# A change to a kernel

A Trainium2 kernel in Tile for eight cores. Each change is traced through the code before it is run; then its result is given, and at the end why.

## The inputs

From the reference program:

~~~python
D_MODEL = 1024
BATCH = 1
SEQ = 512
DEPTH = 1
N_Q_HEADS = 16
N_KV_HEADS = 2
HEAD_DIM = 64
Q_PER_KV = N_Q_HEADS // N_KV_HEADS
WINDOW = 128
BLOCK = 128
ROPE_THETA = 500000.0
ROPE_DIM = HEAD_DIM // 4
ATTN_W = N_Q_HEADS * HEAD_DIM
KV_W = N_KV_HEADS * HEAD_DIM
CONV_CH = D_MODEL
CONV_WIDTH = 31
D_FF = 2816
PLE_DIM = 256
EPS = 1e-6
NEG_INF = -1e30
SPLIT_SIZES = (ATTN_W, KV_W, KV_W, 2 * CONV_CH, 2 * D_MODEL)
D_IN = sum(SPLIT_SIZES)
kernel_name = "hybrid_swa_sink_conformer_conv_macaron_ple"
_drawn_inputs = setup_float32
def setup_float32(seed: int = 0) -> dict:
    key = jax.random.key(0)
    ks = jax.random.split(key, 32)
    def nrm(k, shape, scale):
        return jax.random.normal(k, shape, jnp.float32) * scale
    def gain(k, shape):
        return 1.0 + 0.05 * jax.random.normal(k, shape, jnp.float32)
    L = DEPTH
    return {
        "x": nrm(ks[0], (BATCH, SEQ, D_MODEL), 1.0),
        "p": nrm(ks[1], (DEPTH, BATCH, SEQ, PLE_DIM), 1.0),
        "ffn1_norm": gain(ks[2], (L, D_MODEL)),
        "ffn1_wgu": nrm(ks[3], (L, D_MODEL, 2 * D_FF), D_MODEL ** -0.5),
        "ffn1_wdown": nrm(ks[4], (L, D_FF, D_MODEL), D_FF ** -0.5),
        "mix_norm": gain(ks[5], (L, D_MODEL)),
        "w_in": nrm(ks[6], (L, D_MODEL, D_IN), D_MODEL ** -0.5),
        "q_norm": gain(ks[7], (L, HEAD_DIM)),
        "k_norm": gain(ks[8], (L, HEAD_DIM)),
        "sinks": nrm(ks[9], (L, N_Q_HEADS), 0.5),
        "attn_proj": nrm(ks[10], (L, ATTN_W, D_MODEL), ATTN_W ** -0.5),
        "dw_w": nrm(ks[11], (L, CONV_WIDTH, CONV_CH), CONV_WIDTH ** -0.5),
        "dw_b": nrm(ks[12], (L, CONV_CH), 0.02),
        "conv_ln_g": gain(ks[13], (L, CONV_CH)),
        "conv_ln_b": nrm(ks[14], (L, CONV_CH), 0.02),
        "conv_proj": nrm(ks[15], (L, CONV_CH, D_MODEL), CONV_CH ** -0.5),
        "w_out": nrm(ks[16], (L, D_MODEL, D_MODEL), D_MODEL ** -0.5),
        "ffn2_norm": gain(ks[17], (L, D_MODEL)),
        "ffn2_wgu": nrm(ks[18], (L, D_MODEL, 2 * D_FF), D_MODEL ** -0.5),
        "ffn2_wdown": nrm(ks[19], (L, D_FF, D_MODEL), D_FF ** -0.5),
        "ple_proj": nrm(ks[20], (L, PLE_DIM, D_MODEL), PLE_DIM ** -0.5),
        "ple_norm": gain(ks[21], (L, D_MODEL)),
        "ple_gate_norm": gain(ks[22], (L, D_MODEL)),
        "ple_gate_w": nrm(ks[23], (L, D_MODEL, D_MODEL), D_MODEL ** -0.5),
    }
def setup_float32(seed=0):
    import zlib
    import numpy as np
    out = dict(_drawn_inputs(seed))
    spreads = {}
    factors = {'ffn1_norm': 2.785,
     'mix_norm': 2.999,
     'q_norm': 8.0,
     'k_norm': 8.0,
     'sinks': 59.437,
     'dw_b': 4.876,
     'conv_ln_g': 3.26,
     'conv_ln_b': 8.0,
     'ffn2_norm': 3.318,
     'ple_gate_norm': 53.808,
     'ple_norm': 8.0}
    for name, (base, spread) in spreads.items():
        noise = np.random.default_rng([zlib.crc32(name.encode()), seed]).standard_normal(out[name].shape)
        drawn = base * np.exp(spread * noise) if base else spread * noise
        out[name] = __import__('jax').numpy.asarray(drawn.astype(out[name].dtype))
    for name, factor in factors.items():
        out[name] = (out[name] * factor).astype(out[name].dtype)
    return out
def setup_inputs():
    return {k: jnp.asarray(v).astype(jnp.bfloat16) for k, v in setup_float32(0).items()}
~~~

## The kernel

This version passes the check below. Parts that the changes do not touch are left out, as marked.

~~~python
import ml_dtypes
import numpy as np
import concourse.bass as bass
from concourse import mybir
BF = mybir.dt.bfloat16
F32 = mybir.dt.float32
FH = mybir.dt.float16
I32 = mybir.dt.int32
AF = mybir.ActivationFunctionType
OP = mybir.AluOpType
AX = mybir.AxisListType
NCORE = 8
S = 512
D = 1024
KB = 8
FF = 2816
FS = FF // NCORE
MB = [128, 128, 96]
NCH = 2
CT = S // NCH
TS = CT // NCORE
# ... lines 22 to 28 stand in the diff
        "ffn1_wdown": (None, AW, None),
        "ffn2_wdown": (None, AW, None),
        "dw_w": (None, None, AW),
        "dw_b": (None, AW),
        "sinks": (None, AW),
    }
def _consts():
    q = np.arange(128)[:, None]
# ... lines 37 to 43 left out
    ang = np.arange(S, dtype=np.float32)[:, None] * inv[None, :].astype(np.float32)
# ... lines 45 to 53 left out
def kernel(tc, ins, outs):
    nc = tc.nc
    out = outs[0]
    V, A, P, T = nc.vector, nc.scalar, nc.gpsimd, nc.tensor
# ... lines 58 to 61 left out
    with (
        tc.sbuf_pool(name="wts", bufs=1) as W,
        tc.sbuf_pool(name="act", bufs=1) as X,
        tc.sbuf_pool(name="tmp", bufs=1) as Y,
        tc.psum_pool(name="pmm", bufs=4) as PM,
        tc.psum_pool(name="psm", bufs=1) as PS,
        tc.psum_pool(name="ptr", bufs=2) as PT,
    ):
        def rx(name, shape, dt=FH):
            return [X.tile(shape, dt, name=f"{name}{h}") for h in range(NCH)]
# ... lines 72 to 75 left out
        r2 = [X.tile([128, NCORE, KB * TS], FH, name="r2_0")]
        r2h = [X.tile([128, NCORE, KB * TS // 2], FH, name=f"r2h{i}") for i in range(2)]
# ... lines 78 to 80 left out
        with tc.collective(replica_groups=[list(range(NCORE))], shared_outs=shared, sems=5 * NCH + 5) as cc:
# ... lines 82 to 86 left out
            def a2a(dst, src):
                exch(dst, src, rearrange="R p S f -> S p R f")
            def ag(dst, src):
                exch(dst, src, repeat="R p f -> S p R f")
# ... lines 91 to 95 left out
            xw = X.tile([128, KB, D], BF, name="xw")
            xs = xw[:, 0:4, :]
            xnT = xw[:, 4:8, :].rearrange("p a (b s) -> p (a b) s", s=S).bitcast(FH)
            xo = X.tile([NCH * TS, D], BF, name="xo", tag="xoer")
            pown = X.tile([NCH * TS, 256], BF, name="pown")
# ... lines 101 to 105 left out
            wou = W.tile([128, KB, D], BF, name="wou")
            wgu2 = wgu1
            wd2 = wd1
            wpp = W.tile([128, 2, D], BF, name="wpp")
            wgt = xw
            warm = W.tile([128, 1], F32, name="warm")
            V.memset(warm[:], 0.0)
            A.activation(warm[:], warm[:], AF.Tanh)
# ... lines 114 to 120 stand in the diff
                for _ in range(n):
                    T.matmul(wp[:], wz[:, 0:128], wz[:, 0:256], start=True, stop=True)
            warmup(NWARM)
            sy = nc.sync
            xr = ins["x"][0].rearrange("(t p) f -> p t f", p=128)
            for t in range(2):
                sy.dma_start(out=xs[:, t, :], in_=xr[:, t, :])
            pid = sy.partition_id()
            nrow = 0
            vrow = {}
            for nm, n in (("dw_b", 1), ("mix_norm", 8), ("ffn2_norm", 8), ("ple_gate_norm", 8),
                          ("ple_norm", 8), ("conv_ln_g", 8), ("conv_ln_b", 8)):
                P.dma_start(out=vecs[nrow:nrow + n, :], in_=ins[nm][0, :].rearrange("(k p) -> k p", p=128))
# ... lines 134 to 137 left out
            P.dma_start(out=dww[:], in_=ins["dw_w"][0, :, :])
            P.dma_start(out=cb[:, 128:640], in_=cb_d[:, 128:640])
            P.dma_start(out=cs[:].rearrange("p a b c -> p (a b c)"), in_=cs_d[:, :])
            for i, nm in enumerate(("q_norm", "q_norm", "k_norm")):
                P.dma_start(out=g3b[:, i, :], in_=ins[nm][0, :].partition_broadcast(128))
            P.dma_start(out=snk[:], in_=ins["sinks"][0, :].partition_broadcast(128))
# ... lines 144 to 166 left out
            for h in range(NCH):
                sy.dma_start(out=xo[h * TS:(h + 1) * TS, :], in_=ins["x"][0, bass.ds(pid * TS + h * CT, TS), :])
                sy.dma_start(out=pown[h * TS:(h + 1) * TS, :], in_=ins["p"][0, 0, bass.ds(pid * TS + h * CT, TS), :])
            vin = ins["w_in"][0].rearrange("(k p) f -> p k f", p=128)
            pk = pid // 4
            for c0, src0, n in ((0, pid * 128, 128), (128, pk * 64 + 1024, 64), (192, pk * 64 + 1152, 64),
                                (256, pid * 128 + 1280, 128), (384, pid * 128 + 2304, 128),
                                (512, pid * 256 + 3328, 256)):
                sy.dma_start(out=wmx[:, :, c0:c0 + n], in_=vin[:, :, bass.ds(src0, n)])
# ... lines 176 to 179 left out
            identh = W.tile([128, 128], FH, name="identh")
            V.tensor_copy(identh[:], ident)
            ones = W.tile([128, 128], BF, name="ones")
            P.memset(ones[:], 1.0 / D)
            rmean = ones
            onef = W.tile([3, 128], BF, name="onef")
            P.memset(onef[:], 1.0)
            epsf = W.tile([3, 64], BF, name="epsf")
            P.dma_start(out=epsf[:], in_=eps_d[:, :])
            v1p = PT.tile([128, 8], BF, name="v1p", tag="tr")
            T.transpose(v1p[:], v1[:], ident[0:8, 0:8])
# ... lines 191 to 194 left out
            diag = W.tile([128, NPE[0], 128], BF, name="diag")
            def consts2():
                vt_p = PT.tile([128, 2, 128], BF, name="vt_p", tag="tr")
                T.transpose(vt_p[:, 0, 0:vec_rows], vecs[0:vec_rows, :], ident[0:vec_rows, 0:vec_rows])
                T.transpose(vt_p[:, 1, 0:31], dww[:], ident[0:31, 0:31])
                V.tensor_copy(vt[:], vt_p[:, 0, 0:vec_rows])
                V.tensor_scalar(wdv[:], vt_p[:, 1, 0:31], 0.5, None, OP.mult)
                for j0 in range(0, NPE[0], 8):
                    j1 = min(NPE[0], j0 + 8)
                    P.tensor_tensor(
                        diag[:, j0:j1, :],
                        ident.unsqueeze(1).to_broadcast([128, j1 - j0, 128]),
                        wdv[:, j0:j1].unsqueeze(2).to_broadcast([128, j1 - j0, 128]), OP.mult)
            idf4 = W.tile([128, 128], FH, name="idf4")
# ... lines 209 to 211 left out
            def bc(v, n):
                return v.unsqueeze(2).to_broadcast([128, v.shape[1], n])
# ... lines 214 to 216 left out
            def consts3():
                V.tensor_scalar(idf4[:], identh[:], 4.0, None, OP.mult)
                V.tensor_scalar(gq[:], vec("ple_gate_norm"), 0.25, None, OP.mult)
                V.tensor_copy(snf[:], snk[:].unsqueeze(2).to_broadcast([128, 2, 2]))
                V.tensor_scalar(nsnf[:], snf[:], -1.0, None, OP.mult)
                V.tensor_scalar(g3[:, 0:2, :], g3b[:, 0:2, :], 0.125, None, OP.mult)
                V.tensor_copy(g3[:, 2, :], g3b[:, 2, :])
            ub = X.tile([128, 30 + S], BF, name="ub")
# ... lines 225 to 232 stand in the diff
                    for f in fill:
                        f()
                        break
                y = Y.tile([128, n], F32, name="yy", tag="yy" + tag)
                a = Y.tile([128, n], F32, name="aa", tag="aa" + tag)
                t = Y.tile([128, n], F32, name="tt", tag="tt" + tag)
                V.tensor_scalar(y[:].bitcast(I32), ms.bitcast(I32), -0.5, float(0x5F3759DF), OP.mult, OP.add)
# ... lines 240 to 244 left out
                V.tensor_scalar(a[:], t[:], 0.37524651, -1.25158828, OP.mult, OP.add)
# ... lines 246 to 249 left out
                V.scalar_tensor_tensor(y[:], a[:], 1.87634259, y[:], OP.add, OP.mult)
                return y
            def addeps(ss, n, scale, tag):
                ms = Y.tile([128, n], F32, name="ms", tag="ms" + tag)
                V.tensor_scalar(ms[:], ss, scale, EPS, OP.mult, OP.add)
                return ms[:]
            def sumsq(sq, n, tag="sm"):
                pn = (PT if tag == "tr" else PS).tile([128, n], F32, name="pn", tag=tag)
                T.matmul(pn[:], onef[:], epsf[:, 0:n], start=True, stop=False)
                for k in range(KB):
                    T.matmul(pn[:], ones[:], sq[:, k, :], start=False, stop=(k == KB - 1))
                return pn[:]
# ... lines 262 to 271 stand in the diff
                    (eng or P).tensor_tensor(xg[:], self.xT, bc(vec(self.nm), n), OP.mult)
                    return self
                def mm(self, tag="sm"):
                    self.pn = sumsq(self.q, self.n, tag)
                    return self
                def rs(self, fill=()):
                    self.r = rsq(self.pn, self.n, f"r{self.n}", fill)
                    self.rb = self.r[:].unsqueeze(1).to_broadcast([128, KB, self.n])
                    return self
                def out(self, outt):
                    V.tensor_tensor(outt, self.xg[:], self.rb, OP.mult)
                def send(self, dst):
                    hs = Y.tile([128, KB * TS], FH, name="hs", tag="hs")
                    self.out(hs[:].rearrange("p (t k) -> p k t", k=KB))
                    ag(dst, hs)
            xres = X.tile([128, NCH, KB, TS], F32, name="xres")
            xnd = {}
            def prepN(h):
                ss = Y.tile([128, 3], F32, name="ss", tag="ss")
                jk = [Y.tile([128, D], BF, name="jk", tag="k2", bufs=4) for _ in range(2)]
                A.activation(jk[0][:], xs[:, 2 * h, :], AF.Square, accum_out=ss[:, 0:1])
                x1 = xs[:, 2 * h + 1, :]
                V.scalar_tensor_tensor(jk[1][:, 0:544], x1[:, 0:544], 1.0, x1[:, 0:544], OP.mult, OP.mult, accum_out=ss[:, 1:2])
                A.activation(jk[1][:, 544:D], x1[:, 544:D], AF.Square, accum_out=ss[:, 2:3])
                V.tensor_tensor(ss[:, 1:2], ss[:, 1:2], ss[:, 2:3], OP.add)
                rs = rsq(addeps(ss[:, 0:2], 2, 1.0 / D, "p"), 2, "p")
                for i in range(2):
                    dg = Y.tile([128, 128], FH, name="dgx", tag="dgx", bufs=2)
                    V.tensor_scalar(dg[:], identh[:], rs[:, i:i + 1], None, OP.mult)
                    xnd[2 * h + i] = dg
            def prepT(t):
                o = xnT[:, :, 128 * t:128 * t + 128]
                pts = []
                for j in range(2):
                    pt = PM.tile([128, 4, 128], F32, name="pt", tag="mm")
                    for k in range(4):
                        T.matmul(pt[:, k, :], xs[:, t, 512 * j + 128 * k:512 * j + 128 * k + 128], xnd[t][:], start=True, stop=True)
                    pts.append(pt)
                V.tensor_tensor(o[:, 0:4], pts[0][:], bc(vt1[:, 0:4], 128), OP.mult)
                last = 3 if t % 2 == 0 else 4
                for k in range(last):
                    A.activation(o[:, 4 + k], pts[1][:, k], AF.Copy, scale=vt1[:, 4 + k:5 + k])
                return lambda: V.tensor_scalar(o[:, 7], pts[1][:, 3], vt1[:, 7:8], None, OP.mult)
            def prep_own():
                pt = PT.tile([128, KB, NCH * TS], BF, name="pto", tag="tr")
                for k in range(KB):
                    T.transpose(pt[:, k, :], xo[:, 128 * k:128 * k + 128], ident[0:NCH * TS, 0:NCH * TS])
                A.copy(xres[:].rearrange("p h k t -> p k h t"), pt[:].rearrange("p k (h t) -> p k h t", h=NCH))
# ... lines 320 to 323 left out
            def gu(key, wgu, rhs, i, mid=None, defer=False):
                if i == 0:
                    ats[key] = Y.tile([128, 3, CT], FH, name="at", tag="at", bufs=2)
                at, m = ats[key], MB[i]
                pgs = [PM.tile([128, CT], F32, name="pg", tag="mm") for _ in range(2)]
                th = Y.tile([128, CT], F32, name="th", tag="th", bufs=3)
                for o in range(2):
                    for k in range(KB):
                        c = o * FS + i * 128
                        mm = T.matmul(pgs[o][0:m, :], wgu[:, k, c:c + m], rhs(k), start=(k == 0), stop=(k == KB - 1))
                        firsts.setdefault(key, mm)
                    if o == 0:
                        A.activation(th[0:m, :], pgs[0][0:m, :], AF.Tanh, scale=0.5)
                        if mid is not None:
                            mid()
                post = [lambda: V.scalar_tensor_tensor(th[0:m, :], th[0:m, :], 1.0, pgs[0][0:m, :], OP.add, OP.mult),
# ... lines 340 to 344 left out
            def down(key, wd, rcv, fills={}):
                at = ats[key]
                snd = Y.tile([128, NCORE, KB * TS], FH, name="snd", tag="snd", bufs=2)
                sv = snd[:].rearrange("p r (f t) -> p f r t", t=TS)
                for f in range(0, KB, 2):
                    pd = PM.tile([128, 2, CT], F32, name="pd", tag="mm")
                    for j in range(2):
                        c = (f + j) * 128
                        for i, m in enumerate(MB):
                            T.matmul(pd[:, j, :], wd[0:m, i, c:c + 128], at[0:m, i, :], start=(i == 0), stop=(i == 2))
                    src = pd[:].rearrange("p j (r t) -> p j r t", t=TS)
                    if f == KB - 2:
                        V.tensor_copy(sv[:, f, :, :], src[:, 0])
                        A.copy(sv[:, f + 1, :, :], src[:, 1])
                    elif f % 4 == 0:
                        V.tensor_copy(sv[:, f:f + 2, :, :], src)
                    else:
                        firsts[key, "e"] = A.copy(sv[:, f:f + 2, :, :], src)
# ... lines 363 to 365 left out
            def down_half(key, wd, rcv, hb):
                at = ats[key]
                snd = Y.tile([128, NCORE, KB * HT], FH, name="sndh", tag="snd", bufs=2)
                sv = snd[:].rearrange("p r (f t) -> p f r t", t=HT)
                for f in range(0, KB, 4):
                    pd = PM.tile([128, 4, 128], F32, name="pdh", tag="mm")
                    for j in range(4):
                        c = (f + j) * 128
                        for i, m in enumerate(MB):
                            T.matmul(pd[:, j, :], wd[0:m, i, c:c + 128],
                                     at[0:m, i, :].rearrange("p (r t) -> p r t", t=TS)[:, :, HT * hb:HT * hb + HT],
                                     start=(i == 0), stop=(i == 2))
                    src = pd[:].rearrange("p j (r t) -> p j r t", t=HT)
                    (A.copy if f == 0 else V.tensor_copy)(sv[:, f:f + 4], src)
                a2a(rcv, snd)
            def folds(rcv, h):
                t1 = Y.tile([128, 4, KB * TS], FH, name="t1", tag="k2", bufs=4)
                t2 = Y.tile([128, 2, KB * TS], FH, name="t2", tag="k1", bufs=5)
                t3 = Y.tile([128, KB * TS], F32, name="t3", tag="k1", bufs=5)
                xv = xres[:, h].rearrange("p k t -> p (k t)")
                return [lambda: V.tensor_tensor(t1[:], rcv[:, 0:4, :], rcv[:, 4:8, :], OP.add),
                        lambda: V.tensor_tensor(t2[:], t1[:, 0:2, :], t1[:, 2:4, :], OP.add),
                        lambda: V.tensor_tensor(t3[:], t2[:, 0, :], t2[:, 1, :], OP.add),
                        lambda: V.scalar_tensor_tensor(xv, t3[:], 0.25, xv, OP.mult, OP.add)]
            def fold(rcv, h):
                return [f() for f in folds(rcv, h)][0]
            def tail_fold(h):
                d = st[h]
                nrm = d["fn"] = Norm(None, "ple_gate_norm", TS)
# ... lines 395 to 404 stand in the diff
                        T.matmul(pf[:], identh[:], rv[:, r, k0:k1, :], start=False, stop=(r == NCORE - 1))
                    V.tensor_tensor(nrm.xg[:, k0:k1, HT * hb:HT * hb + HT], pf[:], bc(gq[:, k0:k1], HT), OP.mult)
                    A.activation(nrm.q[:, k0:k1, HT * hb:HT * hb + HT], pf[:], AF.Square, scale=0.25)
                    if hb == 0:
                        yield
                yield
                nrm.mm()
                xh = d["xh"] = Y.tile([128, KB, TS], FH, name="xh", tag="sT")
                yield [lambda pf=pf, hb=hb, k0=k0, k1=k1: V.tensor_scalar(xh[:, k0:k1, HT * hb:HT * hb + HT], pf[:], 0.25, None, OP.mult)
                       for pf, (hb, k0, k1) in zip(pfs, parts)]
            def agv(g):
                return g[:].rearrange("p r (t k) -> p k (r t)", k=KB)
            st = [dict() for _ in range(NCH)]
            def mixA0(h):
                gv = agv(g1[h])
                ms_ = Y.tile([128, NCORE, 4 * TS], BF, name="msn", tag="k2", bufs=4)
                st[h].update(gv=gv, ms=ms_, mv=ms_[:].rearrange("p r (s t) -> p s r t", t=TS))
                pq = PM.tile([128, 2, CT], F32, name="pq", tag="mm")
                for t in range(2):
                    for k in range(KB):
                        mm_ = T.matmul(pq[:, t, :], gv[:, k, 128 * t:128 * t + 128], wmx[:, k, 0:256],
                                 start=(k == 0), stop=(k == KB - 1))
                        mm = mm_ if t == 0 and k == 0 else mm
                st[h]["pq"] = pq
                return mm
            def mixA1(h):
                pq = st[h]["pq"]
                sq = Y.tile([128, 2, 192], F32, name="sqq", tag="sqq")
                A.activation(sq[:], pq[:, :, 0:192], AF.Square)
                A.copy(vs[:, 1 + 2 * h:3 + 2 * h, :], pq[:, :, 192:256])
                ss = Y.tile([128, 6], F32, name="ssq", tag="ssq")
                V.tensor_reduce(ss[:].rearrange("p (a b) -> p a b", a=2), sq[:].rearrange("p a (b d) -> p a b d", d=64), AX.X, OP.add)
                zn = Y.tile([128, 2, 3, 64], F32, name="zn", tag="zn")
                st[h].update(zn=zn, ss=ss)
                return lambda: V.tensor_tensor(zn[:].rearrange("p a b d -> p a (b d)"), pq[:, :, 0:192],
                                               g3[:].rearrange("p b d -> p (b d)").unsqueeze(1).to_broadcast([128, 2, 192]), OP.mult)
            def mixR(h, fill=()):
                st[h]["rs"] = rsq(addeps(st[h]["ss"][:], 6, 1.0 / 64, "q"), 6, "q", fill)
            def mixB(h):
                zn, rs = st[h]["zn"], st[h]["rs"]
                zf = zn[:].rearrange("p a b d -> p (a b) d")
                qk = Y.tile([128, 2, 3, 64], FH, name="qk", tag="k1", bufs=5)
                qf = qk[:].rearrange("p a b d -> p (a b) d")
                zr = Y.tile([128, 2, 3, 16], F32, name="zr", tag="zr")
                ra = Y.tile([128, 2, 3, 16], F32, name="ra", tag="ra")
                rb = Y.tile([128, 2, 3, 16], F32, name="rb", tag="rb")
                cst = cs[:, 2 * h:2 * h + 2]
                def f_add():
                    V.tensor_tensor(qk[:, :, :, 0:16], ra[:], rb[:], OP.add)
                def f_rb(a_, b_):
                    V.tensor_tensor(rb[:, :, :, a_:a_ + 8], zr[:, :, :, b_:b_ + 8],
# ... lines 456 to 462 stand in the diff
                return fs
            def mixU(h, o):
                gv = st[h]["gv"]
                if o == 0:
                    st[h]["pu"] = PM.tile([128, 2, CT], F32, name="pu", tag="mm")
                pu = st[h]["pu"]
                for k in range(KB):
                    mm = T.matmul(pu[:, o, :], wmx[:, k, 256 + 128 * o:384 + 128 * o], gv[:, k, :], start=(k == 0), stop=(k == KB - 1))
                return mm
            def mixU1(h):
                pu = st[h]["pu"]
                th = Y.tile([128, CT], F32, name="thu", tag="th", bufs=3)
                A.activation(th[:], pu[:, 1, :], AF.Tanh, scale=0.5)
                V.scalar_tensor_tensor(ub[:, 30 + CT * h:30 + CT * h + CT], th[:], 1.0, pu[:, 0, :], OP.add, OP.mult)
            def mixG(h, o):
                gv, mv = st[h]["gv"], st[h]["mv"]
                pg = PM.tile([128, CT], F32, name="pgt", tag="mm")
                for k in range(KB):
                    T.matmul(pg[:], wmx[:, k, 512 + 128 * o:640 + 128 * o], gv[:, k, :], start=(k == 0), stop=(k == KB - 1))
                A.activation(mv[:, 2 + o, :, :], pg[:].rearrange("p (r t) -> p r t", t=TS), AF.Tanh, scale=0.5)
            def mixT(h):
                qk = st[h]["qk"]
                pt = PT.tile([128, 4, 128], FH, name="pqk", tag="tr")
                for t in range(2):
                    T.transpose(pt[:, t, :], qk[:, t, 0:2, :].rearrange("p a d -> p (a d)"), identh[:])
                    for i in range(2):
# ... lines 489 to 496 stand in the diff
                qT = st[h]["qT"]
                mx = Y.tile([128, 2, 2], F32, name="mx", tag="mx")
                nm = Y.tile([128, 2, 2], F32, name="nm", tag="nm")
                es = Y.tile([128, 2, 2], F32, name="es", tag="es")
                ls = Y.tile([128, 2, 2], F32, name="ls", tag="ls")
                pr = Y.tile([128, 4, 256], BF, name="pr", tag="k2", bufs=4)
                pss = []
                for hd in range(2):
                    ps = PM.tile([128, 2, 256], F32, name="ps", tag="mm")
# ... lines 506 to 520 stand in the diff
                n = NPE[h]
                last = j1 is None
                j1 = n if last else j1
                if j0 == 0:
                    st[h]["pc"] = PS.tile([128, CT], F32, name="pc", tag="pc", bufs=1)
                pc, mv = st[h]["pc"], st[h]["mv"]
                for j in range(j0, j1):
                    T.matmul(pc[:], diag[:, j, :], ub[:, CT * h + j:CT * h + j + CT], start=(j == 0), stop=False)
                if last:
                    T.matmul(pc[:], identh[:], st[h]["cvl"][:], start=False, stop=True)
                    A.activation(mv[:, 1, :, :], pc[:].rearrange("p (r t) -> p r t", t=TS), AF.Identity,
                                 bias=vt[:, vrow["dw_b"]:vrow["dw_b"] + 1])
            def convP(h, n):
                d = st[h]
                j = d.setdefault("cj", NPE[h])
                if j == NPE[h]:
                    d["cva"] = Y.tile([128, CT], F32, name="cva", tag="cva")
                    d["cvt"] = Y.tile([128, CT], FH, name="cvt", tag="cvt")
                    d["cvl"] = Y.tile([128, CT], FH, name="cvl", tag="cvl")
                for j in range(j, min(j + n, 31)):
                    src, w = ub[:, CT * h + j:CT * h + j + CT], wdv[:, j:j + 1].to_broadcast([128, CT])
                    if j == NPE[h]:
                        P.tensor_tensor(d["cva"][:], src, w, OP.mult)
                    else:
# ... lines 545 to 581 stand in the diff
                for f in range(KB):
                    for k in range(KB):
                        T.matmul(ps[:, f, :], w[:, k, 128 * f:128 * f + 128], rhs(k), start=(k == 0), stop=(k == KB - 1))
            def g4(ap):
                return ap.rearrange("p (r o) t -> p r o t", o=2)
            def postA(h):
                d = st[h]
                m = d["m"] = mr[h][:].rearrange("p r (s t) -> p r s t", t=TS)
                pn = PS.tile([128, TS], F32, name="pmu", tag="sm")
                for k in range(KB):
                    mm = T.matmul(pn[:], rmean[:], m[:, k, 1, :], start=(k == 0), stop=(k == KB - 1))
                mu = Y.tile([128, TS], F32, name="mu", tag="mu")
                yc = Y.tile([128, KB, TS], F32, name="yc", tag="k1", bufs=5)
                sq = Y.tile([128, KB, TS], BF, name="sqy", tag="sqy")
                yg = Y.tile([128, KB, TS], F32, name="yg", tag="k1", bufs=5)
                d.update(sq=sq, yg=yg)
                def f2():
                    V.tensor_tensor(yc[:], m[:, :, 1, :], mu[:].unsqueeze(1).to_broadcast([128, KB, TS]), OP.subtract)
                    A.activation(sq[:], yc[:], AF.Square)
                    P.tensor_tensor(yg[:], yc[:], bc(vec("conv_ln_g"), TS), OP.mult)
                return mm, [lambda: V.tensor_copy(mu[:], pn[:]), f2]
            def postB(h):
                d = st[h]
                d["pa"] = PM.tile([128, KB, TS], F32, name="pa", tag="mm")
                sqmm(d["pa"], wap, lambda k: d["m"][:, k, 0, :])
                m1 = d["m1"] = Y.tile([128, KB, TS], BF, name="m1", tag="m1")
                return lambda: V.scalar_tensor_tensor(g4(m1[:]), d["m"][:, 0:4, 2:4, :], 1.0, g4(d["pa"][:]), OP.add, OP.mult)
            def postM(h):
                st[h]["pv"] = sumsq(st[h]["sq"], TS)
            def postV(h, fill=(), tail=None):
                d = st[h]
                yg = d["yg"]
                rs = rsq(d["pv"], TS, f"r{TS}", fill)
                V.tensor_tensor(yg[:], yg[:], rs[:].unsqueeze(1).to_broadcast([128, KB, TS]), OP.mult)
                V.tensor_tensor(yg[:], yg[:], bc(vec("conv_ln_b"), TS), OP.add)
                th = Y.tile([128, KB, TS], F32, name="thy", tag="k1", bufs=5)
                A.activation(th[:], yg[:], AF.Tanh, scale=0.5)
# ... lines 619 to 621 left out
                V.scalar_tensor_tensor(sT[:], th[:], 1.0, yg[:], OP.add, OP.mult)
            def postC(h):
                d = st[h]
                pcv = PM.tile([128, KB, TS], F32, name="pcv", tag="mm")
                sqmm(pcv, wcp, lambda k: d["sT"][:, k, :])
                m2 = Y.tile([128, KB, TS], F32, name="m2", tag="k1", bufs=5)
                V.scalar_tensor_tensor(g4(m2[:]), d["m"][:, 4:8, 2:4, :], 1.0, g4(pcv[:]), OP.add, OP.mult)
                mg = d["mg"] = Y.tile([128, KB, TS], BF, name="mg", tag="mg")
                V.scalar_tensor_tensor(mg[:], m2[:], 0.5, d["m1"][:], OP.mult, OP.add)
            def postX(h):
                px = PM.tile([128, KB, TS], F32, name="px", tag="mm")
                sqmm(px, wou, lambda k: st[h]["mg"][:, k, :])
                return lambda: V.scalar_tensor_tensor(xres[:, h], px[:], 0.5, xres[:, h], OP.mult, OP.add)
            eT = X.tile([128, KB, NCH * TS], F32, name="eT")
            pl = {}
            def ple1():
                n = NCH * TS
                pt = PT.tile([128, 2, n], BF, name="ptp", tag="tr")
                for k in range(2):
                    T.transpose(pt[:, k, :], pown[:, 128 * k:128 * k + 128], ident[0:n, 0:n])
                pl["t"] = Y.tile([128, 2, n], BF, name="pTt", tag="pTt")
                V.tensor_copy(pl["t"][:], pt[:])
# ... lines 644 to 669 left out
            def finB(h, c):
                d = st[h]
                rb = d["fn"].r[:].unsqueeze(1).to_broadcast([128, 4, TS])
                zf = Y.tile([128, 4, TS], F32, name="zgf", tag="zgf", bufs=2)
# ... lines 674 to 680 left out
            def finP(h, c):
                p0 = 64 * c
                pts = [PT.tile([128, 128], F32, name="ptf", tag="tr") for _ in range(2)]
                for k in range(4):
                    q = p0 + TS * (k // 2)
                    T.matmul(pts[k % 2][q:q + TS, :], st[h]["xh"][:, 4 * c + k, :], identh[:], start=True, stop=False, tile_position=(0, q))
                st[h]["pts", c] = pts
            def finC(h, c):
                ot, pts = st[h]["ot", c], st[h]["pts", c]
                p0 = 64 * c
                for k in range(4):
                    q = p0 + TS * (k // 2)
                    T.matmul(pts[k % 2][q:q + TS, :], ot[:, k, :], identh[:], start=False, stop=True, tile_position=(0, q))
                fs = Y.tile([128, 256], BF, name="fs", tag="fs", bufs=2)
                V.tensor_copy(fs[p0:p0 + 64, 0:128], pts[0][p0:p0 + 64, :])
                A.copy(fs[p0:p0 + 64, 128:256], pts[1][p0:p0 + 64, :])
                st[h]["fs", c] = fs
            def finE(h, c):
                p0 = 64 * c
                ag(fr[2 * h + c], st[h]["fs", c][p0:p0 + 64, :])
            def finD(h, c):
                for q in range(2):
                    eng = sy if q == 0 or h == 0 else A
                    col = 512 * c + 256 * q
                    eng.dma_start(out=out[0, CT * h:CT * h + CT, col:col + 256].rearrange("(r t) f -> t r f", t=TS),
                                 in_=fr[2 * h + c][TS * q:TS * q + TS, :, :])
            def xn(h):
                return lambda k: xnT[:, k, CT * h:CT * h + CT]
            ET = mybir.EngineType
            with tc.manual_schedule():
# ... lines 711 to 723 left out
                down(("a", 0), wd1, r1[0], {2: lambda: fs_.append(prepT(2)), 4: lambda: (prepT(3), fs_[0]())})
# ... lines 725 to 731 left out
                n0.sq()
                d = gu1(1, 2, mid=n0.mm, defer=True)
                n0.rs()
# ... lines 735 to 741 left out
                nop = lambda: None
                mixA0(0)
                mm = mixU(0, 0)
                load_sq(wap, ins["attn_proj"], (6,), mm)
                load_sq(wcp, ins["conv_proj"], (0, 2), mm)
                mixU(0, 1)
                mixA1(0)()
# ... lines 749 to 822 stand in the diff
                box = []
                def p1():
                    _, fp = postA(1)
                    for f in fp:
                        f()
                    box.append(postB(1))
                    postM(1)
                d = gu2(0, 0, mid=p1, defer=True)
                postV(1, [box[0], nop, d[0]], d[1])
# ... lines 832 to 834 left out
                d = gu2(0, 2, mid=lambda: box.append(postX(1)), defer=True)
                d[0]()
                box[-1]()
                n2 = Norm(xres[:, 1], "ffn2_norm", TS).sq()
                d[1]()
                n2.mm()
                n2.rs()
                n2.send(g2[1])
# ... lines 843 to 846 left out
                finS(0, P)
                gu2(1, 2, mid=lambda: st[0]["fn"].mm())
                xh = st[0]["xh"] = Y.tile([128, KB, TS], FH, name="xh", tag="m1")
                P.tensor_copy(xh[:], xres[:, 0])
                st[1]["xr"] = Y.tile([128, KB, TS], FH, name="xr", tag="mg")
                P.tensor_copy(st[1]["xr"][:], xres[:, 1])
                down_half(("b", 1), wd1, r2h[0], 0)
                st[0]["fn"].rs()
# ... lines 855 to 873 left out
                st[1]["fn"].rs(xh1)
# ... lines 875 to 893 left out
~~~

## The check

Each version is built for the chip and then run in the instruction-level simulator with its race detector on. The run must end, and the outputs must be finite and agree with the reference within bounds. A version can fail by a data race, a semaphore race, a deadlock, NaN or inf, wrong values, a read of memory that it has not written, or a refusal by the build. The simulator fills memory that was never written with NaN and refuses most reads of bytes that still belong to an earlier tile. Tile gives a tile its slot at its first write; tiles of one tag take their slots in the order in which the code first writes them, while other ready work may be reordered; a deadlock over slots is found when the kernel is built.

## Change 1, to the kernel above

~~~diff
--- before.py
+++ after.py
@@ -22,7 +22,7 @@
 HT = TS // 2
 EPS = 1e-6
 NWARM = 28
-NPE = (28, 23)
+NPE = (28, 24)
 AW = ("core_a", "core_b", "hbm")
 def input_shard_spec():
     return {
@@ -114,7 +114,7 @@
             A.dma_start(out=cb[:, 0:128], in_=cb_d[:, 0:128])
             v1 = W.tile([8, 128], BF, name="v1")
             A.dma_start(out=v1[:], in_=ins["ffn1_norm"][0, :].rearrange("(k p) -> k p", p=128))
-            wz = X.tile([128, 128 + S], FH, name="kT0")
+            wz = X.tile([128, 128 + S], FH, name="kT")
             V.memset(wz[:], 0.0)
             def warmup(n):
                 wp = PT.tile([128, 256], F32, name="wp", tag="tr")
@@ -225,8 +225,7 @@
             V.memset(ub[:, 0:30], 0.0)
             vs = X.tile([128, 5, 64], BF, name="vs")
             V.memset(vs[:, 0, :], 0.0)
-            kT = [wz, X.tile([128, 128 + S], FH, name="kT1")]
-            V.memset(kT[1][:], 0.0)
+            kT = wz
             def rsq(ms, n, tag, fill=()):
                 fill = iter(fill)
                 def slot():
@@ -262,10 +261,11 @@
             class Norm:
                 def __init__(self, xT, nm, n):
                     self.xT, self.nm, self.n = xT, nm, n
-                def sq(self, xg=None, eng=None):
+                def sq(self, xg=None, eng=None, act=True):
                     n = self.n
                     self.q = Y.tile([128, KB, n], BF, name="sq", tag=f"sq{n}", bufs=2 if n == TS else 1)
-                    A.activation(self.q[:], self.xT, AF.Square)
+                    if act:
+                        A.activation(self.q[:], self.xT, AF.Square)
                     if xg is None:
                         xg = Y.tile([128, KB, n], F32, name="xg", tag="k2" if n != TS else "k1", bufs=4 if n != TS else 5)
                     self.xg = xg
@@ -395,10 +395,13 @@
                 nrm.q = Y.tile([128, KB, TS], BF, name="sq", tag=f"sq{TS}", bufs=2)
                 nrm.xg = Y.tile([128, KB, TS], BF, name="xgf", tag="xgf")
                 parts = [(0, 0, KB), (1, 0, 4), (1, 4, KB)]
-                pfs = [PM.tile([128, k1 - k0, HT], F32, name="pf", tag="mm") for hb, k0, k1 in parts]
-                for pf, (hb, k0, k1) in zip(pfs, parts):
+                pfs = []
+                for hb, k0, k1 in parts:
+                    pf = (PM if hb else PS).tile([128, k1 - k0, HT], F32, name="pf", tag="mm" if hb else "pc")
+                    pfs.append(pf)
                     T.matmul(pf[:], idf4[:], d["xr"][:, k0:k1, HT * hb:HT * hb + HT], start=True, stop=False)
-                yield
+                    if hb == 0:
+                        yield
                 for pf, (hb, k0, k1) in zip(pfs, parts):
                     rv = r2h[hb][:].rearrange("p r (k t) -> p r k t", t=HT)
                     for r in range(NCORE):
@@ -456,7 +459,7 @@
                                     cst[:, :, 1, a_:a_ + 8].unsqueeze(2).to_broadcast([128, 2, 3, 8]), OP.mult)
                 fs = [lambda: V.tensor_tensor(zr[:].rearrange("p a b d -> p (a b) d"), zf[:, :, 0:16],
                                               rs[:].unsqueeze(2).to_broadcast([128, 6, 16]), OP.mult),
-                      lambda: V.tensor_tensor(qf[:, :, 16:64], zf[:, :, 16:64], rs[:].unsqueeze(2).to_broadcast([128, 6, 48]), OP.mult),
+                      lambda: P.tensor_tensor(qf[:, :, 16:64], zf[:, :, 16:64], rs[:].unsqueeze(2).to_broadcast([128, 6, 48]), OP.mult),
                       lambda: V.tensor_tensor(ra[:], zr[:], cst[:, :, 0, :].unsqueeze(2).to_broadcast([128, 2, 3, 16]), OP.mult),
                       lambda: (f_rb(0, 8), f_rb(8, 0)), f_add]
                 st[h]["qk"] = qk
@@ -489,8 +492,7 @@
                         T.transpose(pt[64 * i:64 * i + 64, 2 + t, :], qk[:, t, 2, :], identh[:], tile_position=(0, 64 * i))
                 qT = Y.tile([128, 2, 128], FH, name="qT", tag="qT")
                 c0 = 128 + CT * h
-                for i in range(2):
-                    A.copy(kT[i][64 * i:64 * i + 64, c0:c0 + CT].rearrange("p (t q) -> p t q", t=2), pt[64 * i:64 * i + 64, 2:4, :])
+                A.copy(kT[:, c0:c0 + CT].rearrange("p (t q) -> p t q", t=2), pt[:, 2:4, :])
                 st[h]["qT"] = qT
                 return lambda: V.tensor_copy(qT[:], pt[:, 0:2, :])
             def mixS(h):
@@ -506,15 +508,16 @@
                     pss.append(ps)
                     for n in range(2):
                         T.matmul(ps[:, n, :], ident, mask0 if (h == 0 and n == 0) else mask, start=True, stop=False)
-                        T.matmul(ps[:, n, :], qT[:, n, :], kT[hd][:, (2 * h + n) * 128:(2 * h + n) * 128 + 256], start=False, stop=True)
+                        p0, c0 = 64 * hd, (2 * h + n) * 128
+                        T.matmul(ps[:, n, :], qT[p0:p0 + 64, n, :], kT[p0:p0 + 64, c0:c0 + 256], start=False, stop=True,
+                                 tile_position=(p0, 0))
                 def soft(hd):
                     V.tensor_reduce(mx[:, hd, :], pss[hd][:], AX.X, OP.max)
                     V.scalar_tensor_tensor(nm[:, hd, :], mx[:, hd, :], -1.0, nsnf[:, hd, :], OP.mult, OP.min)
                     V.tensor_tensor(es[:, hd, :], snf[:, hd, :], nm[:, hd, :], OP.add)
                     for n in range(2):
                         A.activation(pr[:, 2 * hd + n, :], pss[hd][:, n, :], AF.Exp, bias=nm[:, hd, n:n + 1], accum_out=ls[:, hd, n:n + 1])
-                    if hd == 1:
-                        A.activation(es[:], es[:], AF.Exp)
+                    A.activation(es[:, hd, :], es[:, hd, :], AF.Exp)
                 st[h].update(ls=ls, es=es, pr=pr)
                 return soft
             def conv(h, j0, j1=None):
@@ -545,37 +548,38 @@
                         P.tensor_tensor(d["cvt"][:], src, w, OP.mult)
                         P.tensor_tensor((d["cvl"] if j == 30 else d["cva"])[:], d["cvt"][:], d["cva"][:], OP.add)
                     d["cj"] = j + 1
-            def mixP1(h):
-                ls, es = st[h]["ls"], st[h]["es"]
-                rd = Y.tile([128, 2, 2], F32, name="rd", tag="rd")
-                dg = Y.tile([128, 4, 128], FH, name="dg", tag="k1", bufs=5)
-                st[h]["dg"] = dg
-                def f_dg(i):
-                    V.tensor_scalar(dg[:, i, :], identh[:], rd[:, i // 2, i % 2:i % 2 + 1], None, OP.mult)
-                return [lambda: V.tensor_tensor(ls[:], ls[:], es[:], OP.add), lambda: V.reciprocal(rd[:], ls[:]),
-                        lambda: f_dg(0), lambda: f_dg(1), lambda: (f_dg(2), f_dg(3))]
-            def mixP2a(h):
-                pr, dg = st[h]["pr"], st[h]["dg"]
-                pp = [PM.tile([128, 4, 128], F32, name="pp", tag="mm") for _ in range(2)]
-                for i in range(4):
+            def mixP1(h, hd):
+                d = st[h]
+                ls, es = d["ls"], d["es"]
+                if hd == 0:
+                    d["rd"] = Y.tile([128, 2, 2], F32, name="rd", tag="rd")
+                    d["dg"] = Y.tile([128, 4, 128], FH, name="dg", tag="k1", bufs=5)
+                rd, dg = d["rd"], d["dg"]
+                def f_dg(n):
+                    V.tensor_scalar(dg[:, 2 * hd + n, :], identh[:], rd[:, hd, n:n + 1], None, OP.mult)
+                return [lambda: V.tensor_tensor(ls[:, hd, :], ls[:, hd, :], es[:, hd, :], OP.add),
+                        lambda: V.reciprocal(rd[:, hd, :], ls[:, hd, :]),
+                        lambda: f_dg(0), lambda: f_dg(1)]
+            def mixP2a(h, hd):
+                d = st[h]
+                pr, dg = d["pr"], d["dg"]
+                if hd == 0:
+                    d["pT"] = Y.tile([128, 8, 128], BF, name="pT", tag="k2", bufs=4)
+                pp = d["pp", hd] = PM.tile([128, 4, 128], F32, name="pp", tag="mm")
+                for i in range(2):
                     for b in range(2):
-                        T.matmul(pp[i // 2][:, 2 * (i % 2) + b, :], pr[:, i, 128 * b:128 * b + 128], dg[:, i, :], start=True, stop=True)
-                st[h]["pp"] = pp
-            def mixP2b(h):
-                pp = st[h]["pp"]
-                pT = Y.tile([128, 8, 128], BF, name="pT", tag="k2", bufs=4)
-                st[h]["pT"] = pT
-                A.copy(pT[:, 0:4, :], pp[0][:])
-                V.tensor_copy(pT[:, 4:8, :], pp[1][:])
+                        T.matmul(pp[:, 2 * i + b, :], pr[:, 2 * hd + i, 128 * b:128 * b + 128], dg[:, 2 * hd + i, :], start=True, stop=True)
+            def mixP2b(h, hd):
+                (A.copy if hd == 0 else V.tensor_copy)(st[h]["pT"][:, 4 * hd:4 * hd + 4, :], st[h]["pp", hd][:])
             def mixP3a(h, eng):
                 pT, mv, ms_ = st[h]["pT"], st[h]["mv"], st[h]["ms"]
-                po = PS.tile([128, CT], F32, name="po", tag="sm")
+                po = PT.tile([128, CT], F32, name="po", tag="tr")
                 for hd in range(2):
                     for n in range(2):
                         for b in range(2):
                             T.matmul(po[64 * hd:64 * hd + 64, 128 * n:128 * n + 128], vs[:, 2 * h + n + b, :],
                                      pT[:, 2 * (2 * hd + n) + b, :], start=(b == 0), stop=(b == 1))
-                eng(mv[:, 0, :, :], po[:].rearrange("p (r t) -> p r t", t=TS))
+                return lambda: eng(mv[:, 0, :, :], po[:].rearrange("p (r t) -> p r t", t=TS))
             def mixP3b(h):
                 a2a(mr[h], st[h]["ms"])
             def sqmm(ps, w, rhs):
@@ -749,74 +753,87 @@
                 fl[0]()
                 mixR(0, [fl[1], fl[2], fl[3], lambda: mixU1(0)])
                 n1 = Norm(xres[:, 1], "mix_norm", TS).sq()
-                convP(0, 2)
+                fb = mixB(0)
+                fb[1]()
                 mixG(0, 0)
                 mixG(0, 1)
-                for f in mixB(0):
-                    f()
-                conv(0, 0, 3)
                 n1.mm()
-                conv(0, 3, 8)
-                tq = mixT(0)
-                n1.rs([nop, nop, nop, nop, tq])
+                convP(0, 2)
+                conv(0, 0, 10)
+                n1.rs([fb[0], fb[2], fb[3], fb[4]])
                 n1.send(g1[1])
                 convP(0, 31)
-                conv(0, 8, 14)
+                mixT(0)()
+                conv(0, 10, 14)
                 sf = mixS(0)
                 sf(0)
                 sf(1)
-                conv(0, 14)
-                for f in mixP1(0):
+                conv(0, 14, 20)
+                for f in mixP1(0, 0):
                     f()
                 mm = mixA0(1)
                 load_sq(wcp, ins["conv_proj"], (4, 6), mm)
-                mixP2a(0)
+                mixP2a(0, 0)
+                conv(0, 20)
+                mixP2b(0, 0)
+                for f in mixP1(0, 1):
+                    f()
+                mixP2a(0, 1)
+                mixP2b(0, 1)
                 zn = mixA1(1)
                 mixU(1, 0)
-                mixP2b(0)
                 zn()
-                mixP3a(0, A.copy)
+                mixP3a(0, A.copy)()
                 mixP3b(0)
                 mixU(1, 1)
-                mixR(1, [nop, nop, lambda: mixU1(1)])
-                convP(1, 3)
-                mixG(1, 0)
+                mixR(1, [nop, nop, nop, nop, lambda: mixU1(1)])
                 fb = mixB(1)
                 fb[0]()
                 fb[1]()
+                convP(1, 2)
+                mixG(1, 0)
                 mm, fp = postA(0)
                 load_sq(wou, ins["w_out"], (0, 2, 4, 6), mm)
                 load_gu(wgu1, ins["ffn2_wgu"], mm)
                 load_dn(wd1, ins["ffn2_wdown"], mm)
                 fp[0]()
+                fb[2]()
                 fp[1]()
                 convP(1, 31)
+                pl["n"].sq(act=False)
                 m1 = postB(0)
-                for f in fb[2:]:
-                    f()
+                fb[3]()
+                fb[4]()
                 postM(0)
                 tq = mixT(1)
                 mixG(1, 1)
                 postV(0, [nop, m1, nop, tq])
                 sf = mixS(1)
-                conv(1, 0, 4)
+                conv(1, 0, 6)
                 sf(0)
                 sf(1)
                 postC(0)
-                conv(1, 4, 9)
-                postX(0)()
+                for f in mixP1(1, 0):
+                    f()
+                conv(1, 6, 11)
+                px = postX(0)
+                mixP2a(1, 0)
+                mixP2b(1, 0)
+                for f in mixP1(1, 1):
+                    f()
+                mixP2a(1, 1)
+                px()
                 n2 = Norm(xres[:, 0], "ffn2_norm", TS).sq()
-                pl["n"].sq()
-                conv(1, 9, 12)
+                mixP2b(1, 1)
+                conv(1, 11, 16)
                 n2.mm()
-                n2.rs(mixP1(1))
+                po = mixP3a(1, V.tensor_copy)
+                conv(1, 16)
+                n2.rs([nop, po])
+                mixP3b(1)
                 n2.send(g2[0])
-                mixP2a(1)
-                conv(1, 12)
-                mixP2b(1)
+                A.activation(pl["n"].q[:], pl["n"].xT, AF.Square)
                 pl["n"].mm("tr")
-                mixP3a(1, V.tensor_copy)
-                mixP3b(1)
                 ple3()
                 g2v = [agv(g) for g in g2]
                 gu2 = lambda h, i, **kw: gu(("b", h), wgu1, lambda k: g2v[h][:, k, :], i, **kw)
~~~

### Trace

1. Hunks in order.
 - `NPE = (28, 24)`: one more tap of half 1 goes to TensorE and one fewer to GpSimd.
 - `wz` is renamed `kT`. The list of two tiles becomes `kT = wz`, and the second tile and its memset go.
 - `Norm.sq` gains `act`.
 - `tail_fold`: the first `pf` moves to PS tag "pc", and a yield moves.
 - `mixB`: `fs[1]` moves from VectorE to GpSimd.
 - `mixT`: one copy into all 128 partitions of `kT`.
 - `mixS`: 64-row matmuls with `tile_position=(p0, 0)`; the exp of `es` is per head.
 - `mixP1/2a/2b` are split per head. `po` moves from "sm" to "tr", and its copy becomes a lambda.
 - The main schedule is reordered.

2. Taps. `conv(1)` runs j = 0..5, 6..10, 11..15, 16..23, then the `identh` matmul with `cvl` and stop. `diag` holds `NPE[0]` = 28 entries, so 23 is in range. `convP(1, 2)` handles j = 24 (mult into `cva`) and 25. `convP(1, 31)` runs 26..30, and j = 30 writes `cvl`. That is 31 taps, each once. For half 0, `convP(0, 2)` does 28 and 29, the next call does 30, and `conv` runs 0..9, 10..13, 14..19, 20..27. `cvl` of each half is issued before the closing `conv`.

3. Is every byte of `kT` written before it is read? `V.memset(wz[:], 0.0)` covers all 640 columns on 128 partitions. `mixT(0)` writes columns 128..383, and `mixS(0)` reads 0..255 and 128..383, the first 128 being zero padding behind `mask0`. `mixT(1)` writes 384..639; `mixS(1)` reads 256..511 and 384..639. The transposes put k on both halves of `pt[:, 2:4]` through `64 * i`, so the single copy carries k to partitions 0..63 and 64..127. Warmup reads of `wz` precede the copy, and Tile orders that overwrite.

4. Is the score still right? `qT` holds head 0 on partitions 0..63 and head 1 on 64..127. Before, the other half of each `kT` was zero, so a 128-row product equalled a 64-row one. `qT[p0:p0+64]` and `kT[p0:p0+64]` start together at 0 or 64, and the Trainium skill's TensorE page requires the row tile to match that start. The output starts at partition 0, which agrees with column 0.

5. Can two row tiles collide in a PSUM bank? The PSUM page warns that different row tiles must not write one bank at once, and Tile gives TensorE pairs only queue order. Issue order for hd=0: mask n=0 (128 rows), tile (0,0), mask n=1 (128 rows), tile (0,0). hd=1 starts with a 128-row mask into another `ps` tile, then tile (64,0). Within one `mixS` call tiles (0,0) and (64,0) are never in one bank, since each head has its own `ps`. The full mask shares row groups with either tile, so a disjoint-row overlap does not arise within a bank. Flags: mask n=1 with start clears the bits of the bank, but the n=0 group is finished by then.

6. `soft` per head: `es[:, hd, :]` is written by VectorE and exponentiated in place; `ls[:, hd, n]` comes from the accumulator. `mixP1(h, 0)` touches only index 0 of `ls`, `es` and `rd`; head 1's call comes after and fills index 1. `dg[:, 2*hd + n]` gives 0,1 then 2,3. `pp` holds indices 2i+b, copied to `pT[:, 4*hd:4*hd+4]`, so `pT[2*(2hd+n)+b]` keeps its meaning for `mixP3a`.

7. `fs[1]` on GpSimd: are the operands legal? `zn`, `rs` and `qk` are Y tiles in SBUF, none in PSUM. It writes columns 16..63 while `f_add` writes 0..15. In half 0 `fb[1]()` runs before `fb[0]`, but they share only reads of `zn` and `rs`, both written already by `mixA1(0)()` and `mixR(0, ...)`. `mixT(0)` follows `n1.send`.
 - Do the four fills of `n1.rs([fb[0], fb[2], fb[3], fb[4]])` all run? The passing code placed `tq` fifth in the same call, so at least five places exist; that also covers the fifth entry of `mixR(1, ...)`.

8. Slots of "mm" (4 banks). First writes in order: pq0, pu0, pg, pg, ps, ps, pq1, ppA, ppB, pu1, pg, pa, pg, ps, ps, pcv, px, ppA', ppB'. Taken in that order:
 - ps, ps replace pq0 and pu0, both read out by `mixA1(0)()` and `mixU1(0)`.
 - pq1 and ppA replace the gate tiles.
 - ppB and pu1 replace ps and ps, read by `sf`.
 - Between them pg, pa and the next pg replace pq1, ppA and ppB, read by `zn()`, `mixP2b(0, 0)` and `mixP2b(0, 1)`.
 - `mixS(1)` replaces pu1 and pg; pcv replaces pa after `m1` in the fills of `postV`.
 - px replaces the second pg; ppA', ppB' replace ps, ps.
 Each release is issued before the first write that needs it, so no cycle forms.

9. "tr" (2): pqk0, po0, pqk1, po1, then `pn` of `mm("tr")`. pqk1 needs pqk0, read by `mixT(0)()`; po1 needs po0, copied by `mixP3a(0, A.copy)()`; `pn` needs pqk1, read by `tq`. "sm" (1): n1's `pn`, `pmu`, `pv`, n2's `pn`, each read before the next. `po` no longer sits in that bank while `n2.rs([nop, po])` reads `pn`. `mixP3b(1)` follows the copy in program order.

10. "k2" (4): msn0, pr0, pT0, msn1, xg64, pr1, pT1. `pl["n"].sq(act=False)` now writes its xg earlier. Last live set: msn1, xg64, pr1, pT1, exactly four, with msn0, pr0 and pT0 finished by `mixP3b(0)`. "k1" (5): t2, t3, xg1, qk0, dg0, qk1, yc, yg, thy, m2, dg1, n2's xg. The reads of qk0, dg0, qk1 and yc, by `mixT(0)`, `mixP2a(0, 1)`, `mixT(1)` and `f2`, are issued before the first writes of thy, m2, dg1 and n2's xg. No first write waits on a later instruction.

11. `pl["n"].q` with `act=False`: is it ever read unwritten? `A.activation(pl["n"].q[:], pl["n"].xT, AF.Square)` stands directly before `pl["n"].mm("tr")`. `pl["n"]` existed at the old call, and no `ple` call lies between the new place and that one.

12. `tail_fold`: `pf` for hb=0 is [128, 8, 16] fp32, 512 bytes, in the "pc" bank. `conv(1)`'s tile there ends with its Identity activation. The first resume writes part 0; the second writes parts 1 and 2, then folds part 0 and yields at `if hb == 0: yield`. The yield count is unchanged. Its callers are in left-out lines, so their places cannot be traced.

13. Collective order: `mixP3b(1)` now precedes `n2.send(g2[0])`, alike on every core. `exch` is left out; nothing printed ties these two destinations together. `cvl` of half 1 overwrites that of half 0 only after `conv(0, 20)` on TensorE, issued earlier.

14. Weighing: no fault was found. The riskiest new access is the 64-row matmul with `tile_position=(p0, 0)`; the separate `ps` per head in each call keeps tiles (0,0) and (64,0) out of one bank. Remaining doubt lies in the left-out `exch` and the tail calls. The forecast is a pass.

Verdict before the run: it passes the check (chance of passing: 83 in 100).

### Result

The version passed the check.

## Why change 1 passed

A near version deadlocked:

~~~text
concourse.bass_interp.DeadlockException: Deadlock detected!
Tile po_1337 (needed by I-1338, InstMatmult from kernel.py::580) is waiting for a slot of tag 'sm' of pool 'psm' (bufs=1); all of that tag's slots are held by pn_1327.
If the tiles on a line above must be live at the same time, raise bufs= for their tag or give some of them another tag.
Core 0, ins I-1339, InstMatmult from kernel.py::580 deadlocked waiting for instruction I-1338, InstMatmult from kernel.py::580 to start in instruction I-1339
Core 0, ins I-1340, InstMatmult from kernel.py::580 deadlocked waiting for instruction I-1339, InstMatmult from kernel.py::580 to start in instruction I-1340
[cut]
~~~

From that version to this one:

~~~diff
--- before.py
+++ after.py
@@ -574,5 +574,5 @@
             def mixP3a(h, eng):
                 pT, mv, ms_ = st[h]["pT"], st[h]["mv"], st[h]["ms"]
-                po = PS.tile([128, CT], F32, name="po", tag="sm")
+                po = PT.tile([128, CT], F32, name="po", tag="tr")
                 for hd in range(2):
                     for n in range(2):
~~~

The change moves `po = mixP3a(1, V.tensor_copy)` between `n2.mm()` and `n2.rs([nop, po])`. `n2.mm()` fills `pn` in the one "sm" slot, and `pn` is read only inside `n2.rs`, which stands after the first `po` matmul. The kernel runs under `tc.manual_schedule()`.

The near version did that. Its message says `po_1337` waits for 'sm' (bufs=1) while `pn_1327` holds it; `pn_1327` is likely the one from `n2.mm()`, since half 0's `po` follows `n1.rs`. The only differing line is the allocation of `po`.

Here `po = PT.tile([128, CT], F32, name="po", tag="tr")` draws from two slots. In order they hold pqk0, po0, pqk1, po1. po1 takes the slot of po0, already copied by `mixP3a(0, A.copy)()`. The later `pl["n"].mm("tr")` takes that of pqk1, whose reader `tq` is a fill of `postV`.

In the passing kernel before the change, "sm" served because `mixP3a(1, V.tensor_copy)` came after `n2.rs(mixP1(1))` had read `pn`. The rule comes from the message and from Tile's slot assignment at first write.

On a chip. No chip run of this version is shown, and a pass in the simulator leaves that open.

The trace in hindsight. The forecast was right. Step 9 decided it: it followed "tr" through five tiles and saw that `po` "no longer sits in that bank" while `n2.rs` reads `pn`, which is the near version's deadlock. Recounted, the "k2" count of step 10, the taps of step 2 and the `kT` columns of step 3 agree with the code.

Step 7's number of fill places was inferred from the earlier fifth entry, as the body of `rsq` is partly left out. Steps 12 and 13 left the callers of `tail_fold` and `exch` open. The pass settles these for the simulator only.

To carry over. When a matmul group moves between a PSUM tile's fill and its reader under a manual schedule, check that the two tiles do not share a tag with one slot, and walk the new tag's tiles in first-write order to see that each earlier reader is already issued.
